# A change to a kernel

A Trainium2 kernel in raw Bass. Each change is traced through the code before it is run; then its result is given, and at the end why.

## The inputs

From the reference program:

~~~python
D_MODEL = 1024
BATCH = 1
SEQ = 512
DEPTH = 2
DEC_BATCH = 8
DEC_SEQ = 4
PAST_LEN = 4096
PAGE_SIZE = 128
N_MIXERS = 2
N_GLA = (DEPTH + 1) // 2
N_HGRN = DEPTH // 2
CHUNK = 64
GLA_HEADS = 4
GLA_KEY_DIM = D_MODEL // 2
GLA_VAL_DIM = D_MODEL
GLA_DK = GLA_KEY_DIM // GLA_HEADS
GLA_DV = GLA_VAL_DIM // GLA_HEADS
GLA_GATE_RANK = 16
GLA_GATE_NORM = 16.0
HGRN_EXPAND = 128
HGRN_HEADS = D_MODEL // HGRN_EXPAND
HGRN_F_DIM = D_MODEL
HGRN_I_DIM = D_MODEL
HGRN_DF = HGRN_F_DIM // HGRN_HEADS
HGRN_DI = HGRN_I_DIM // HGRN_HEADS
D_FF = 2816
PLE_DIM = 256
RMS_EPS = 1e-6
kernel_name = 'hybrid_gla_hgrn2_macaron_step'
_drawn_inputs = setup_inputs
def setup_inputs(seed: int = 0) -> dict:
    key = jax.random.key(seed)
    ks = iter(jax.random.split(key, 40))
    nrm = lambda shape, scale: jax.random.normal(next(ks), shape, jnp.float32) * scale
    gain = lambda shape: 1.0 + nrm(shape, 0.02)
    D = D_MODEL
    gla_in_w = 2 * GLA_KEY_DIM + 2 * GLA_VAL_DIM + GLA_GATE_RANK
    hgrn_in_w = 2 * HGRN_F_DIM + 2 * HGRN_I_DIM
    return {
        'x_prompt': nrm((BATCH, SEQ, D), 1.0),
        'x_sample': nrm((DEC_BATCH, DEC_SEQ, D), 1.0),
        'state_gla': nrm((N_GLA, DEC_BATCH, GLA_HEADS, GLA_DK, GLA_DV), 0.5),
        'state_hgrn': nrm((N_HGRN, DEC_BATCH, HGRN_HEADS, HGRN_DF, HGRN_DI), 0.5),
        'p_prompt': nrm((DEPTH, BATCH, SEQ, PLE_DIM), 1.0),
        'p_sample': nrm((DEPTH, DEC_BATCH, DEC_SEQ, PLE_DIM), 1.0),
        'ffn1_norm': gain((DEPTH, D)),
        'ffn1_w_gu': nrm((DEPTH, D, 2 * D_FF), D ** -0.5),
        'ffn1_w_down': nrm((DEPTH, D_FF, D), D_FF ** -0.5),
        'mix_norm': gain((DEPTH, D)),
        'gla_w_in': nrm((N_GLA, D, gla_in_w), D ** -0.5),
        'gla_w_gk_up': nrm((N_GLA, GLA_GATE_RANK, GLA_KEY_DIM), GLA_GATE_RANK ** -0.5),
        'gla_b_gk': nrm((N_GLA, GLA_KEY_DIM), 0.1),
        'gla_gn': gain((N_GLA, GLA_DV)),
        'gla_w_out': nrm((N_GLA, GLA_VAL_DIM, D), GLA_VAL_DIM ** -0.5),
        'hgrn_w_in': nrm((N_HGRN, D, hgrn_in_w), D ** -0.5),
        'hgrn_gn': gain((N_HGRN, HGRN_DI)),
        'hgrn_w_out': nrm((N_HGRN, HGRN_I_DIM, D), HGRN_I_DIM ** -0.5),
        'hgrn_lower_bounds': nrm((DEPTH, HGRN_F_DIM), 0.1),
        'ffn2_norm': gain((DEPTH, D)),
        'ffn2_w_gu': nrm((DEPTH, D, 2 * D_FF), D ** -0.5),
        'ffn2_w_down': nrm((DEPTH, D_FF, D), D_FF ** -0.5),
        'ple_norm': gain((DEPTH, D)),
        'ple_w_gate': nrm((DEPTH, D, D), D ** -0.5),
        'ple_w_proj': nrm((DEPTH, PLE_DIM, D), PLE_DIM ** -0.5),
        'final_norm': gain((D,)),
    }
def setup_inputs(seed=0):
    import zlib
    import numpy as np
    out = dict(_drawn_inputs(seed))
    spreads = {}
    factors = {'ffn1_norm': 3.729,
     'gla_gn': 15.034,
     'hgrn_gn': 57.296,
     'ffn2_norm': 6.566,
     'ple_norm': 64.0,
     'final_norm': 7.773}
    for name, (base, spread) in spreads.items():
        noise = np.random.default_rng([zlib.crc32(name.encode()), seed]).standard_normal(out[name].shape)
        drawn = base * np.exp(spread * noise) if base else spread * noise
        out[name] = __import__('jax').numpy.asarray(drawn.astype(out[name].dtype))
    for name, factor in factors.items():
        out[name] = (out[name] * factor).astype(out[name].dtype)
    return out
~~~

## The kernel

This version passes the check below. Parts that the changes do not touch are left out, as marked.

~~~python
from contextlib import ExitStack
import concourse.bass as bass
from concourse import mybir
ALU = mybir.AluOpType
ACT = mybir.ActivationFunctionType
F32 = mybir.dt.float32
F32R = mybir.dt.float32r
U32 = mybir.dt.uint32
P = 128
D = 1024
KT_D = D // P
T_PROMPT = 512
N_SEQ, T_SEQ = 8, 4
T_SAMPLE = N_SEQ * T_SEQ
T = T_PROMPT + T_SAMPLE
# ... lines 16 to 22 left out
ROW_GN = 9 * KT_D
# ... lines 24 to 39 left out
LASTTILE = T - P
SROW = P - T_SAMPLE
# ... lines 42 to 64 left out
        self.gi = gi
        self.gla = gi < 2
# ... lines 67 to 103 left out
V_BANKS = [0, 1, 2, 3, 7]
# ... lines 105 to 108 left out
def _build(nc, a, o, ctx):
    def sb(name, shape, dt=F32, where=ctx):
        return where.enter_context(nc.sbuf_tensor(name, shape, dt))
    ps = ctx.enter_context(nc.psum_tensor("ps", [P, 8, 512], F32))
# ... lines 113 to 120 left out
    ones = sb("ones", [P, P])
# ... lines 122 to 128 left out
    rstd = sb("rstd", [P, T])
    rstdT = sb("rstd_tok", [P, 5])
    ssq = sb("ssq", [P, T])
    tG = sb("t_gate", [P, T])
    tU = sb("t_up", [P, T])
    DEC = sb("decay_chunk", [P, 4, NCH])
    DECS = sb("decay_seq", [P, 4, N_SEQ])
# ... lines 136 to 160 left out
    with ExitStack() as region:
        Q = sb("q", [P, 4 * T], F32, region)
        K = sb("k", [P, 4 * T], F32, region)
        G = sb("gate_sum", [P, 4 * T], F32, region)
        V = sb("v_tok", [P, 5, VCOLS], F32, region)
        AT = sb("attn", [P, 16, P], F32, region)
# ... lines 167 to 172 left out
    with ExitStack() as region:
        for nm, w in (("al_q", 4 * T), ("al_k", 4 * T), ("al_g", 4 * T), ("al_v", 5 * VCOLS), ("al_at", 16 * P),
                      ("al_ats", 4 * T_SAMPLE), ("al_og", KT_D * T)):
# ... lines 176 to 179 left out
        ST = sb("states", [P, 4, VCOLS], F32, region)
    with ExitStack() as region:
        for nm, w in (("al3_q", 4 * T), ("al3_k", 4 * T), ("al3_g", 4 * T), ("al3_v", 5 * VCOLS), ("al3_at", 16 * P),
                      ("al3_ats", 4 * T_SAMPLE)):
# ... lines 184 to 196 left out
    ROWS = rstd[0:VROWS, 0:P]
# ... lines 198 to 200 left out
    gn = vecs[:, ROW_GN:ROW_GN + 3]
    bgk = vecs[:, ROW_BGK:ROW_BGK + 4]
    lbr = vecs[:, ROW_LB:VROWS].rearrange("p (l m) -> p l m", m=KT_D)
    names = (
        "raw0 raw1 raw2 raw3 hi_made lo_made mm_units pc masks_made const_dma x_in w_gkup_in p_in s0_in out_y "
        "out_state dve_const pool_const ident_made x_turned h_done uh_done sq_done u_done ssq_added norm_mm "
# ... lines 207 to 211 left out
        "kd_turned kds_turned vec_turned vec_made kd_out u_mm s_made kmask_made us_mm snew_made o_mm os_mm "
        "sq_mm sq_out ks_made seqmask_made os_out o_out osq_made var_mm var_ln ors_made og_pre og_silu og_made og_made_p out_hi out_lo ple_t ple_sig "
        "p_turned p_feat p_hi p_lo p_out ple_mm ple_x u_free y_even y_made y_turned ssq_turned y_out_a y_out_v"
# ... lines 215 to 234 left out
    KTS = tU[:, 0:P]
    QTS = tU[:, P:2 * P].rearrange("p (i t) -> p i t", i=2)
    SQ = G[:, 2 * T:2 * T + 1024].rearrange("p (i n) -> p i n", i=2)
    O2 = K[:, :].rearrange("p (j t) -> p j t", j=4)
# ... lines 239 to 244 left out
    def odd_chunks(ap, step=1):
        return view(ap, P if step == 1 else 2 * P - 1, [(2 * P, 2), (step, P)])
    def chunk_of(t, x):
        return t[:, x * P:(x + 1) * P]
    def prompt_of(t, h):
        return t[:, h * T_PROMPT:(h + 1) * T_PROMPT]
    def sample_of(t, gr, h):
        t0 = gr.NH * T_PROMPT + h * T_SAMPLE
        return t[:, t0:t0 + T_SAMPLE]
    def samples(t, gr):
        return t[:, gr.NH * T_PROMPT:gr.NH * T]
# ... lines 256 to 270 left out
    DK, EQ = EX[:, 0:2 * T], EX[:, 2 * T:4 * T]
    def p_sample_col(kt):
        return HALF + 32 + kt * T_SAMPLE
    T3, T2, T1, T4 = range(4)
    S3, S1, S2, S4 = range(4)
    P7 = ssq[:, 0:HALF]
# ... lines 277 to 283 left out
        return 16 * (n // RING + 1 + (NK // 2) * sum(n >= START["ffn", f] + UP_UNITS for f in range(4)))
    def half_slot(w, base, h, n=1):
        return w[:, (base + h // 2) % RING, (h % 2) * 512:(h % 2) * 512 + n * 512]
    def nth(F, per, k, i):
        return per * (NK * F + k) + i
# ... lines 289 to 294 stand in the diff
        def load_unit(base, i, j, src, nkt, width):
            n = base + j
            slot = n % RING
            if n >= RING:
                sp.wait_ge(s["lo_made"], n - RING + 1)
            sp.dma_start(RAW[:, slot, 0:nkt * width].rearrange("p (k n) -> p k n", k=nkt), src)\
              .then_inc(raw_sem[slot], 16)
        def cols(w, k0, k1, c0, n):
            v = w.rearrange("(k p) n -> p k n", p=P)
            return v[:, k0:k1, bass.ds(c0, n)]
        def ffn(F):
            l, base = F // 2, START["ffn", F]
            gu, dn = w_gu[F % 2][l], w_dn[F % 2][l]
            for j in range(UP_UNITS):
                load_unit(base, 0, j, cols(gu, 0, KT_D, (j // 2) * P + (j % 2) * F_FF, P), KT_D, P)
            for k in range(NK):
# ... lines 311 to 315 left out
                for slot, c0 in ((g, 0), (u, F_FF)):
                    sp.dma_start(RAW[:, slot, :].rearrange("p (k n) -> p k n", k=KT_D), cols(gu, 0, KT_D, c0 + (k + PLAIN) * P, P))\
                      .then_inc(raw_sem[slot], 16)
            for m in range(KT_D):
                for u, (k0, k1) in enumerate(DOWN_KT):
                    if m == 0 and u in (0, 2):
                        sp.wait_ge(s["sums_made"], nth(F, 3, NK - 2 + u // 2, 3))
                    load_unit(base + UP_UNITS, 0, m * 3 + u, cols(dn, k0, k1, m * P, P), k1 - k0, P)
        def token_loads():
            sp.dma_start(XIN[:, 0:4, :], a["x_prompt"][0].rearrange("(c p) d -> p c d", p=P)).then_inc(s["x_in"], 16)
            sp.dma_start(XIN[0:T_SAMPLE, 4, :], a["x_sample"].rearrange("b t d -> (b t) d")).then_inc(s["x_in"], 16)
        def state_loads(gr):
            st = a["state_gla"] if gr.gla else a["state_hgrn"]
# ... lines 329 to 336 left out
        def store_states(gr):
            out_p = o["gla_p"] if gr.gla else o["hgrn_p"]
            out_s = o["gla_s"] if gr.gla else o["hgrn_s"]
# ... lines 340 to 347 left out
        def mix_sources(gr):
            w = a["gla_w_in"][0] if gr.gla else a["hgrn_w_in"][0]
            q0 = gr.h0 * P
            k0 = (512 if gr.gla else 1024) + gr.h0 * P
            v0 = (1024 if gr.gla else 2048) + gr.g * VCOLS
            g0 = (2048 if gr.gla else 3072) + gr.g * VCOLS
            qs, ks = [q0 + P * h for h in range(gr.NH)], [k0 + P * h for h in range(gr.NH)]
            feats = ([3088 - P] if gr.has_r else []) + (qs + ks if gr.gla else ks + qs)
            gates = [(cols(w, 0, KT_D, g0 + P * t, P), KT_D, P) for t in range(4)]
            return [(cols(w, 0, KT_D, c, P), KT_D, P) for c in feats] + gates[:1] + \
                [(cols(w, 2 * u, 2 * u + 2, v0, VCOLS), 2, VCOLS) for u in range(4)] + gates[1:]
        def out_sources(l):
            w = (a["gla_w_out"] if l == 0 else a["hgrn_w_out"])[0]
            return [(cols(w, 0, KT_D, m * P, P), KT_D, P) for m in range(KT_D)]
        def mixer(l):
            groups = GROUPS[2 * l:2 * l + 2]
            n = groups[0].start
            for i, src in enumerate([mix_sources(groups[0]), mix_sources(groups[1]), out_sources(l)]):
                for j, (ap, nkt, width) in enumerate(src):
# ... lines 367 to 372 left out
        def ple(l):
            n = START["ple", l]
            for i, m in enumerate(PLE_ORDER):
                if m is None:
                    u = i - 2
                    load_unit(n + i, 0, 0, cols(a["ple_w_proj"][l], 0, 2, u * 512, 512), 2, 512)
                else:
                    load_unit(n + i, 0, 0, cols(a["ple_w_gate"][l], 0, KT_D, m * P, P), KT_D, P)
                if i == 3:
                    sp.wait_ge(s["h_done"], 8 * (4 * l + 3) + 8)
                    sp.dma_start(PIN[:, 0:4, :], a["p_prompt"][l, 0].rearrange("(c p) d -> p c d", p=P)).then_inc(s["p_in"], 16)
                    sp.dma_start(PIN[0:T_SAMPLE, 4, :], a["p_sample"][l].rearrange("b t d -> (b t) d")).then_inc(s["p_in"], 16)
# ... lines 385 to 391 left out
        for c in range(5):
# ... lines 393 to 395 left out
            else:
                sp.dma_start(o["y_s"].rearrange("b t d -> (b t) d"), YT[0:T_SAMPLE, 4, :]).then_inc(s["out_y"], 16)
# ... lines 398 to 400 left out
    def _(pe):
# ... lines 402 to 406 left out
        def products(slot, nk, k0, kt_total, bank, xh, xl, m0=0, kw=P, before=None, w0=0, cut=HALF, read=None):
            for k in range(nk):
# ... lines 409 to 411 left out
                for part, (wk, x) in enumerate((("h", xh), ("h", xl), ("l", xh))):
                    for hf, (t0, t1) in enumerate(((0, cut), (cut, T))):
                        mm = pe.matmul(ps[:, bank + hf, 0:t1 - t0], weights(slot, w0 + k, wk, m0, P, kw),
# ... lines 415 to 423 left out
        def norm(e, by_token=False):
            pe.wait_ge(s["ssq_added"], 8 * e + 8)
# ... lines 426 to 428 left out
            if by_token:
                for c in range(5):
                    t0 = c * P if c < 4 else LASTTILE
                    mm = pe.matmul(ps[:, 4, 300 + c:301 + c], ssq[:, t0:t0 + P], ones[:, 0:1], start=True, stop=True)
            mm.then_inc(s["norm_mm"], 1)
        def ffn(F):
# ... lines 435 to 454 left out
            def product(h, xh, xl, bank, start):
                for k in range(KH):
                    for part, (w, x) in enumerate(((WH, xh), (WH, xl), (WL, xh))):
                        mm = pe.matmul(ps[:, bank, 0:HALF], half_slot(w, base, h)[:, k * P:(k + 1) * P], x(k),
                                       start=start and k == 0 and part == 0, stop=k == KH - 1 and part == 2,
                                       skip_group_check=True)
# ... lines 461 to 508 left out
        def feature_tile(gr, j, n):
# ... lines 510 to 538 left out
            products(n % RING, KT_D, 0, KT_D, b, UH, UL,
                     before=wait_u(e) if j == 0 and gr.g == 0 else None,
                     cut=T_PROMPT // 2 if gr.has_r <= j < gr.nfeat else HALF).then_inc(s["mm_units"], 1)
# ... lines 542 to 565 left out
        def values(gr, u, n):
            unit_ready(n)
            for c in range(5):
                t0 = c * P if c < 4 else LASTTILE
# ... lines 570 to 583 left out
        def diagonal(gr):
# ... lines 585 to 588 left out
            if not gr.gla:
# ... lines 590 to 595 left out
        def level(gr, l):
# ... lines 597 to 619 left out
            if l < 2:
                for h in range(NH):
                    mm = pe.matmul(ps[0:T_SAMPLE, 6, (8 + 4 * l + h) * 16:(9 + 4 * l + h) * 16],
                                   KTS[:, h * 32:(h + 1) * 32] if l else sample_of(K, gr, h),
                                   QTS[:, l, h * 16:(h + 1) * 16], start=True, stop=True)
            if l == 0:
                for h in range(NH):
                    mm = pe.matmul(ps[0:T_SAMPLE, 6, h * 32:(h + 1) * 32], sample_of(K, gr, h), sample_of(Q, gr, h),
                                   start=True, stop=True)
            mm.then_inc(s["lvl_mm"], 1)
        def gk(gr, heads):
            for h in heads:
# ... lines 632 to 634 left out
                for hf, (t0, t1) in enumerate(((0, 2 * P), (2 * P, T))):
                    mm = pe.matmul(ps[:, 2 * h + hf, 0:t1 - t0], WUP[:, h * P:(h + 1) * P], RT[:, t0:t1],
                                   start=True, stop=True)
                mm.then_inc(s["gk_mm"], 1)
        def mix(gr):
# ... lines 640 to 656 left out
            for j in range(4):
# ... lines 658 to 661 left out
                for c in range(NCH):
                    pe.matmul(ps[:, 4 + j, c * P:(c + 1) * P], V[:, c, j * P:(j + 1) * P], AT[:, h * NCH + c, :],
                              start=(c == 0), stop=False, skip_group_check=True)
# ... lines 665 to 685 left out
            def inter(j):
                h = j // gr.vt_per_head
                for c in range(1, NCH):
                    mm = pe.matmul(ps[:, 4 + j, c * P:(c + 1) * P], ST[:, c - 1, j * P:(j + 1) * P],
                                   chunk_of(Q, h * NCH + c), start=False, stop=(c == NCH - 1), skip_group_check=True)
# ... lines 691 to 695 left out
            for j in range(4):
                h = j // gr.vt_per_head
                pe.matmul(ps[:, 1, j * 32:(j + 1) * 32], V[0:T_SAMPLE, 4, j * P:(j + 1) * P], ATS[0:T_SAMPLE, h, :],
                          start=(j == 0), stop=False, skip_group_check=True)
            pe.wait_ge(s["sq_out"], gi + 1)
            for j in range(4):
                for i in range(2):
                    mm = pe.matmul(ps[:, 1, j * 32:(j + 1) * 32], SQ[:, i, j * P:(j + 1) * P], SEL[:, i, :],
                                   start=False, stop=(j == 3 and i == 1), skip_group_check=True)
            mm.then_inc(s["os_mm"], 1)
            inter(2)
# ... lines 707 to 714 stand in the diff
                        mm = pe.matmul(dst, ones[:, :], O2[:, h * vt + t, t0:t1], start=(t == 0), stop=(t == vt - 1))
            mm.then_inc(s["var_mm"], 1)
        def sequences(gr, part):
            gi, bs = gr.gi, SEQ_PARTS[part]
            if part == 0:
# ... lines 720 to 769 left out
        def ple(l):
            n = START["ple", l]
            e = 4 * l + 3
            for i, m in enumerate(PLE_ORDER):
# ... lines 774 to 783 left out
                if m == 0:
# ... lines 785 to 787 left out
                    for kt in range(2):
                        for c in range(4):
                            turn_chunk(ps[:, 6 + kt, c * P:(c + 1) * P], PIN[:, c, kt * P:(kt + 1) * P], c)
                        mm = pe.transpose(ps[:, 1, p_sample_col(kt):p_sample_col(kt) + T_SAMPLE],
                                          PIN[0:T_SAMPLE, 4, kt * P:(kt + 1) * P], ident[0:T_SAMPLE, 0:T_SAMPLE])
# ... lines 793 to 804 left out
        def turn(src, m, bank):
            for c in range(4):
                turn_chunk(psf[:, bank * 512 + c * P:bank * 512 + (c + 1) * P], src[:, c, m * P:(m + 1) * P], c)
            return pe.transpose(psf[:, bank * 512 + 4 * P:bank * 512 + 4 * P + T_SAMPLE],
                                src[0:T_SAMPLE, 4, m * P:(m + 1) * P], ident[0:T_SAMPLE, 0:T_SAMPLE])
# ... lines 810 to 831 left out
        def turn_out(c, m):
            cols = P if c < 4 else T_SAMPLE
            pe.wait_ge(s["y_made"], m + 1)
            return pe.transpose(psf[0:cols, (2 * (c % 4)) * 512 + m * P:(2 * (c % 4)) * 512 + (m + 1) * P],
                                YF[:, m, c * P:c * P + cols], ident[:, :])
        for m in range(KT_D):
            for c in range(3):
# ... lines 839 to 850 stand in the diff
                pe.wait_ge(s["ln_done"], N_LN)
            else:
                pe.wait_ge(s["y_out_v"], 1)
            for m in range(KT_D):
                mm = turn_out(c, m)
            mm.then_inc(s["y_turned"], 1)
    @block.scalar
    def _(act):
# ... lines 859 to 868 left out
        def square_out(e, m):
            act.wait_ge(s["h_done"], 8 * e + m + 1)
            act.wait_ge(s["ssq_added"], 8 * e + m - 1)
            act.activation((tG, tU)[m % 2][:, :], H[:, m, :], ACT.Square).then_inc(s["sq_done"], 1)
        def scaled_out(m):
            act.activation(YF[:, m, :], H[:, m, :], ACT.Copy, scale=gain_of(8, m)).then_inc(s["y_even"], 1)
            act.wait_ge(s["y_even"], m + 1)
            act.activation(odd_chunks(YF[:, m, :]), odd_chunks(H[:, m, :], -1), ACT.Copy, scale=gain_of(8, m))\
# ... lines 877 to 879 left out
        def tile_out(e, m, mc):
            act.wait_ge(s["h_done"], m + (8 * e + 1))
            if not isinstance(m, int) or 8 * e + m >= 2:
                act.wait_ge(s["ssq_added"], m + (8 * e - 1))
# ... lines 884 to 888 left out
            act.activation((tG, tU)[mc % 2][:, :], flat_of(H, m), ACT.Square).then_inc(s["sq_done"], 1)
# ... lines 890 to 892 left out
        def norm(e, by_token=False):
# ... lines 894 to 897 left out
            act.activation(halves(rstd[:, :]), pair(4), ACT.Ln, bias=consts[:, 0:1], scale=1.0 / D).then_inc(s["ln_done"], 1)
# ... lines 899 to 902 left out
            act.activation(rstd[:, :], rstd[:, :], ACT.Exp, scale=-0.5).then_inc(s["rstd_done"], 1)
        def ffn(F):
# ... lines 905 to 935 left out
            def part_copy(k, i):
                b = 4 * (k % 2) + i
                act.wait_ge(s["prod_mm"], prod_no(F, k, ("P1", "P6")[i]))
                if k >= 2:
                    act.wait_ge(s["prod_out"], nth(F, 4, k - 2, 4))
                act.activation(ps[:, b + 1, 0:HALF], ps[:, b, 0:HALF], ACT.Copy).then_inc(s["part_copied"], 1)
# ... lines 942 to 946 left out
            def up_out(f):
# ... lines 948 to 951 left out
                act.activation(halves(tU[:, :]), pair(4 * f + 2), ACT.Copy, scale=-1.0).then_inc(s["up_evicted"], 1)
# ... lines 953 to 971 left out
            for i, (t, sign) in enumerate(((T1, -1.0), (T2, -1.0), (T3, 1.0), (T4, -1.0))):
                act.wait_ge(s["diff_u"], 16 * F + 4 * i + 4)
                act.activation(TD[:, t, 0, :], TDF[:, t, 1, :], ACT.Copy, scale=sign).then_inc(s["diff_hi"], 1)
            high_rows(0)
            up_out(0)
            silu(0)
            high_sum2(0)
# ... lines 979 to 988 stand in the diff
                part_copy(k, 1)
                if k + 1 < NK:
                    high_rows(k + 1)
                else:
# ... lines 993 to 1017 left out
        def features(gr):
            n = gr.start
            for j in range(gr.nfeat):
# ... lines 1021 to 1023 left out
                if not gr.gla and j == 4:
                    gate(gr)
                if not gr.gla and j == 6:
                    gate_end(gr)
                if not gr.gla and j == 7:
# ... lines 1029 to 1034 left out
            for kind, j, levels in gr.steps[:-2]:
                ahead(n)
                n += 1
                for lv in levels:
                    if lv == "diag":
                        if not gr.gla:
# ... lines 1041 to 1055 left out
        def queries(gr, h0, h1):
            act.wait_ge(s["feat_out"], gr.feat0 + 4 + h1)
            parts = [Q[:, h0 * T_PROMPT:h1 * T_PROMPT], Q[:, 4 * T_PROMPT + h0 * T_SAMPLE:4 * T_PROMPT + h1 * T_SAMPLE]]
            for q in parts:
                ins = act.activation(q, q, ACT.Silu)
            ins.then_inc(s["q_made"], 1)
        def values_out(gr, tiles):
            act.wait_ge(s["mm_units"], gr.v_unit + 4)
            act.wait_ge(s["rstd_done"], gr.norm + 1)
            for c in tiles:
                if c < 4:
                    ins = act.activation(V[:, c, :], ps[:, V_BANKS[c], :], ACT.Copy, scale=rstdT[:, c:c + 1])
                else:
                    for j in range(REP):
                        ins = act.activation(V[32 * j:32 * j + 32, c, :], ps[SROW:P, V_BANKS[c], :], ACT.Copy,
                                             scale=rstdT[SROW:P, c:c + 1])
                ins.then_inc(s["v_out"], 1)
        def level_queries(gr, l):
# ... lines 1074 to 1082 left out
            for r in range(2):
                ins = act.activation(compact(EQ, gr, L, r), query_half(G, gr, L, r), ACT.Exp, scale=gs)
            ins.then_inc(s["eq_made"], 1)
            if l == 0:
                if gr.gla:
# ... lines 1088 to 1090 left out
                for r in range(2):
                    ins = act.activation(two_chunks(KTb[:, 0, :], gr, L, r), key_half(K, gr, L, r), ACT.Copy)
                ins.then_inc(s["k0_made"], 1)
# ... lines 1094 to 1098 left out
        def level_out(gr, l):
# ... lines 1100 to 1104 left out
            for r in range(2):
                for i in range(64 // L):
                    rows = slice(2 * L * i + L * r, 2 * L * i + L * r + L)
                    ins = act.activation(view(AT[rows], (P if r else L) + 2 * L * i, [(2 * P, 2 * NH), (1, L)]),
                                         view(psf[rows], 512 * b0 + 64 * r + L * i, [(P, 2 * NH), (1, L)]), ACT.Copy)
            ins.then_inc(s["lvl_out"], 1)
        def gate(gr):
            if gr.gla:
# ... lines 1113 to 1142 left out
        def mix(gr):
# ... lines 1144 to 1157 left out
                act.wait_ge(s["kd_turned"], N_KD[gi] + part + 1)
                act.activation(KD[:, 8 * part:8 * part + 8, :].rearrange("p x k -> p (x k)"), psf[:, 0:8 * P], ACT.Copy)\
                   .then_inc(s["kd_out"], 1)
            act.wait_ge(s["feat_out"], gr.feat0 + gr.nfeat + 4)
            act.activation(OG[:, 4 * gr.g:4 * gr.g + 4, :], OG[:, 4 * gr.g:4 * gr.g + 4, :], ACT.Silu).then_inc(s["og_silu"], 1)
# ... lines 1163 to 1172 stand in the diff
            act.wait_ge(s["seqmask_made"], 2)
            for i in range(2):
                act.activation(KM(i)[:, 0:NH * P], ps[:, 0, 0:NH * P], ACT.Copy, scale=seqmask[:, i, 0:1])\
                   .then_inc(s["kmask_made"], 1)
            if gr.g == 1:
# ... lines 1178 to 1183 left out
            act.activation(ORS[:, 0:NH, 0:T_PROMPT], ps[:, 4:4 + NH, :], ACT.Ln, bias=consts[:, 0:1], scale=1.0 / gr.V)\
               .then_inc(s["var_ln"], 1)
            act.activation(ORS[:, 0:NH, T_PROMPT:T], ps[:, 1, P:P + NH * T_SAMPLE].rearrange("p (h t) -> p h t", h=NH),
# ... lines 1187 to 1190 left out
        def out_high(l):
            for j in range(4):
                if j == 0:
                    act.wait_ge(s["og_pre"], 10 * l + 10)
# ... lines 1195 to 1202 left out
        def ple(l):
# ... lines 1204 to 1208 left out
            for i, m in enumerate(PLE_ORDER):
# ... lines 1210 to 1273 left out
        act.activation(rstdT[0:T_SAMPLE, 4:5], ps[0:T_SAMPLE, 6, 4:5], ACT.Ln, bias=consts[0:T_SAMPLE, 0:1], scale=1.0 / D)\
# ... lines 1275 to 1277 left out
        act.activation(rstdT[0:T_SAMPLE, 4:5], rstdT[0:T_SAMPLE, 4:5], ACT.Exp, scale=-0.5).then_inc(s["rstd_done"], 1)
# ... lines 1279 to 1283 left out
    def _(dve):
# ... lines 1285 to 1300 left out
        def ffn(F):
            base, e = START["ffn", F], 2 * F
            t1, t2 = slice(0, HALF), slice(HALF, T)
            def gate_out(f):
# ... lines 1305 to 1308 left out
                dve.tensor_tensor(halves(tG[:, :]), pair(4 * f), halves(rstd[:, :]), ALU.mult).then_inc(s["tg_done"], 1)
            def diffs():
                def td(t, i):
                    return TDF[:, t, 1, i * HALF:(i + 1) * HALF]
                for i in range(KH):
                    dve.wait_ge(s["b11_made"], 4 * F + i + 1)
                    dve.scalar_tensor_tensor(out=td(T1, i), in0=H[:, i, t2], scalar=gains[:, gain_row(e), i:i + 1],
                                             in1=SUM[:, i, 0:HALF], op0=ALU.mult, op1=ALU.subtract).then_inc(s["diff_u"], 1)
                for i in range(KH):
                    dve.wait_ge(s["diff_u"], 16 * F + i + 1)
                    dve.scalar_tensor_tensor(out=td(T2, i), in0=H[:, KH + i, t2], scalar=gains[:, gain_row(e), KH + i:KH + i + 1],
                                             in1=td(T1, i), op0=ALU.mult, op1=ALU.subtract).then_inc(s["diff_u"], 1)
# ... lines 1321 to 1323 left out
                for i in range(KH):
                    dve.scalar_tensor_tensor(out=td(T4, i), in0=H[:, KH + i, t1], scalar=gains[:, gain_row(e), KH + i:KH + i + 1],
                                             in1=td(T2, i), op0=ALU.mult, op1=ALU.subtract).then_inc(s["diff_u"], 1)
# ... lines 1327 to 1333 left out
            def sums(k):
# ... lines 1335 to 1366 left out
            def out11(k):
                dve.wait_ge(s["hid_mul"], NF * F + PLAIN + k)
                dve.wait_ge(s["prod_mm"], prod_no(F, k, "P2"))
                dve.tensor_tensor(tG[:, t1], ps[:, 4 * (k % 2), 0:HALF], rstd[:, t1], ALU.mult).then_inc(s["prod_out"], 1)
            def out22(k):
# ... lines 1372 to 1374 left out
                dve.tensor_tensor(tU[:, t2], ps[:, b + 1, 0:HALF], P7, ALU.add).then_inc(s["prod_out"], 1)
            def out21(k):
                b = 4 * (k % 2)
                dve.wait_ge(s["prod_mm"], prod_no(F, k, "P4"))
                dve.tensor_tensor(tU[:, t1], ps[:, b + 2, 0:HALF], P7, ALU.add).then_inc(s["prod_out"], 1)
            def out12(k):
                dve.wait_ge(s["prod_mm"], prod_no(F, k, "P3"))
                dve.tensor_tensor(tG[:, t2], ps[:, 4 * (k % 2) + 1, 0:HALF], rstd[:, t2], ALU.mult).then_inc(s["prod_out"], 1)
            def last_hidden():
# ... lines 1384 to 1386 left out
                dve.tensor_tensor(HID[:, NF - 1, :], tG[:, :], tU[:, :], ALU.mult).then_inc(s["hid_mul"], 1)
# ... lines 1388 to 1435 left out
            for m in range(KT_D):
# ... lines 1437 to 1441 left out
                dve.scalar_tensor_tensor(out=pair(b), in0=pair(b), scalar=-0.5, in1=halves(rstd[:, :]),
                                         op0=ALU.mult, op1=ALU.mult).then_inc(s["down_scaled"], 1)
# ... lines 1444 to 1446 left out
        def feature_out(gr, j, n, dst, scale=None):
# ... lines 1448 to 1450 left out
            if scale is None:
                dve.tensor_tensor(halves(dst), src, halves(rstd[:, :]), ALU.mult).then_inc(s["feat_out"], 1)
            else:
                dve.scalar_tensor_tensor(out=halves(dst), in0=src, scalar=scale, in1=halves(rstd[:, :]),
                                         op0=ALU.mult, op1=ALU.mult).then_inc(s["feat_out"], 1)
        def head_out(gr, j, n, t, h, scale):
# ... lines 1457 to 1459 left out
            for dst, src, r in ((prompt_of(t, h).rearrange("p (a n) -> p a n", a=2), ps[:, b:b + 2, 0:2 * P], halves(rstd[:, 0:T_PROMPT])),
                                (sample_of(t, gr, h), ps[:, b + 1, 2 * P:2 * P + T_SAMPLE], rstd[:, T_PROMPT:T])):
                if scale is None:
                    ins = dve.tensor_tensor(dst, src, r, ALU.mult)
                else:
                    ins = dve.scalar_tensor_tensor(out=dst, in0=src, scalar=scale, in1=r, op0=ALU.mult, op1=ALU.mult)
            ins.then_inc(s["feat_out"], 1)
# ... lines 1467 to 1474 left out
        def features(gr):
# ... lines 1476 to 1479 left out
            if gr.gi == 1:
                dve.wait_ge(s["x_out"], 4)
                dve.tensor_copy(halves(G[:, 0:2 * T_PROMPT]), OG[:, 6:8, 0:T_PROMPT])
                dve.tensor_copy(halves(samples(G, gr)), OG[:, 6:8, T_PROMPT:T]).then_inc(s["x_made"], 1)
# ... lines 1484 to 1542 left out
        def diagonal(gr):
            dve.wait_ge(s["diag_mm"], gr.gi + 1)
            X = gr.NH * NCH
            dve.tensor_tensor(AT[:, 0:X, :], psf[:, 2048:2048 + X * P].rearrange("p (x n) -> p x n", x=X),
                              ident[:, :].rearrange("p (o n) -> p o n", o=1).to_broadcast([P, X, P]),
                              ALU.mult).then_inc(s["diag_out"], 1)
        def level_out(gr, l):
# ... lines 1550 to 1553 left out
            if l == 0:
                S = T_SAMPLE
                dve.tensor_tensor(ATS[0:S, 0:NH, :], ps[0:S, 6, 0:NH * 32].rearrange("p (x n) -> p x n", x=NH),
                                  ident[0:S, 0:S].rearrange("p (o n) -> p o n", o=1).to_broadcast([S, NH, S]),
                                  ALU.mult).then_inc(s["sdiag_out"], 1)
# ... lines 1559 to 1565 left out
            for r in range(2):
                ins = dve.copy_predicated(query_half(AT, gr, L, r), view(masks[:, l, r, :].bitcast(U32), 0, msk),
                                          compact(psf[:, 512 * b0:512 * b0 + 1024], gr, L, r))
            ins.then_inc(s["lvl_out"], 1)
            if l < 2:
                S = T_SAMPLE
# ... lines 1572 to 1576 left out
        def level_diffs(gr, l):
# ... lines 1578 to 1584 left out
            for r in range(2):
                ins = dve.tensor_tensor(compact(DK, gr, L, r), last_key(G, gr, L, r), key_half(G, gr, L, r), ALU.subtract)
            ins.then_inc(s["diff_made"], 1)
        def level_gates(gr, l):
# ... lines 1589 to 1593 left out
            for r in range(2):
                g2 = query_half(G, gr, L, r)
                ins = dve.tensor_tensor(g2, g2, last_key(G, gr, L, r), ALU.add)
            ins.then_inc(s["gate_made"], 1)
        def level_keys(gr, l):
# ... lines 1599 to 1601 left out
            if not gr.gla:
                dve.wait_ge(s["k_made"], gi - 1)
            dve.wait_ge(s["ek_made"], n1)
            if l == 1:
                dve.wait_ge(s["kt_zero"], gi + 1)
                kts = KTS[:, 0:gr.NH * 32].rearrange("p (n l) -> p n l", l=2 * L)[:, :, 0:L]
                dve.tensor_tensor(kts, sample_blocks(K, gr, L)[0], sample_compact(DK, gr, L), ALU.mult)
            for r in range(2):
                ins = dve.tensor_tensor(two_chunks(KTb[:, l % 2, :], gr, L, r), key_half(K, gr, L, r),
                                        compact(DK, gr, L, r), ALU.mult)
            ins.then_inc(s["kt_made"], 1)
# ... lines 1613 to 1616 left out
        def log_sigmoid(gr):
            gi = gr.gi
            dve.wait_ge(s["gate_ln"], gi + 1)
            if gr.gla:
# ... lines 1621 to 1628 left out
        def gate(gr):
            k = gr.gi - 1
            dve.wait_ge(s["ls_made"], k)
            for h in range(4):
                for g in head_parts(G, gr, h):
                    ins = dve.tensor_scalar(g, g, L1M[:, gr.h0 + h:gr.h0 + h + 1], None, ALU.add)
            ins.then_inc(s["c_made"], 1)
# ... lines 1636 to 1638 left out
        def gate_diff(gr):
            dve.wait_ge(s["c_made"], gr.gi - 1)
            for h in range(4):
                for x, g in zip(head_parts(GX, gr, h), head_parts(G, gr, h)):
                    ins = dve.tensor_scalar(x, g, LLB[:, gr.h0 + h:gr.h0 + h + 1], None, ALU.subtract)
            ins.then_inc(s["gd_made"], 1)
        def gate_end(gr):
# ... lines 1646 to 1648 left out
            for h in range(4):
                for g, x in zip(head_parts(G, gr, h), head_parts(GX, gr, h)):
                    ins = dve.scalar_tensor_tensor(out=g, in0=g, scalar=LLB[:, gr.h0 + h:gr.h0 + h + 1], in1=x,
                                                   op0=ALU.max, op1=ALU.add)
            ins.then_inc(s["gate_made"], 1)
        def mix(gr):
            gi, NH = gr.gi, gr.NH
            if gr.gla:
# ... lines 1657 to 1665 left out
            if gr.gla:
# ... lines 1667 to 1671 left out
            dve.tensor_tensor(K[:, 0:NH * T], K[:, 0:NH * T], EX[:, 0:NH * T], ALU.mult).then_inc(s["kdec_made"], 1)
            dve.wait_ge(s["kdec_made"], gi + 1)
            dve.tensor_copy(KR[:, 0:NH], samples(K, gr).rearrange("p (h o t) -> p h o t", h=NH, o=1)
                            .to_broadcast([P, NH, REP, T_SAMPLE])).then_inc(s["ks_made"], 1)
            dve.wait_ge(s["chunk_exp"], gi + 1)
            dve.tensor_tensor(Q[:, 0:NH * T], Q[:, 0:NH * T], EP[:, 0:NH * T], ALU.mult)\
# ... lines 1678 to 1683 left out
            for c in range(1, NCH):
                dve.wait_ge(s["u_mm"], 4 * gi + c + 1)
                dve.wait_ge(s["s_made"], 4 * gi + c)
                for h in range(NH):
                    hv = slice(h * gr.V, (h + 1) * gr.V)
                    ins = dve.scalar_tensor_tensor(out=ST[:, c, hv], in0=ST[:, c - 1, hv], scalar=DEC[:, h, c:c + 1],
# ... lines 1690 to 1711 stand in the diff
                out_low(gr.layer, 0, 0, 2)
# ... lines 1713 to 1719 stand in the diff
            dve.wait_ge(s["us_mm"], 3 * gr.gi + part + 1)
            for b in SEQ_PARTS[part]:
                for h in range(gr.NH):
                    hv = slice(h * gr.V, (h + 1) * gr.V)
                    ins = dve.scalar_tensor_tensor(out=S0[:, b, hv], in0=S0[:, b, hv], scalar=DECS[:, h, b:b + 1],
                                                   in1=ps[:, US_BANKS[b % 3], hv], op0=ALU.mult, op1=ALU.add)
                ins.then_inc(s["snew_made"], 1)
# ... lines 1727 to 1744 left out
        def ple(l):
            e, n = 4 * l + 3, START["ple", l]
            def residual(m):
                dve.wait_ge(s["ple_sig"], 8 * l + m + 1)
                dve.tensor_tensor(GT[:, m, :], PX[:, m, :], GT[:, m, :], ALU.mult).then_inc(s["ple_x"], 1)
                dve.wait_ge(s["ple_x"], 8 * l + m + 1)
                dve.tensor_tensor(H[:, m, :], H[:, m, :], GT[:, m, :], ALU.add).then_inc(s["h_done"], 1)
            for i, m in enumerate(PLE_ORDER):
# ... lines 1753 to 1755 left out
                if m == 0:
                    dve.wait_ge(s["p_turned"], l + 1)
                    for kt in range(2):
                        dve.tensor_copy(PT[:, kt, 0:T_PROMPT], ps[:, 6 + kt, :]).then_inc(s["p_feat"], 1)
                        dve.tensor_copy(PT[:, kt, T_PROMPT:T], ps[:, 1, p_sample_col(kt):p_sample_col(kt) + T_SAMPLE])\
                           .then_inc(s["p_feat"], 1)
                if m is not None:
# ... lines 1763 to 1773 left out
                    dve.tensor_tensor(halves(GT[:, m, :]), pair(2 * (m % 4)), halves(rstd[:, :]), ALU.mult).then_inc(s["ple_t"], 1)
# ... lines 1775 to 1793 left out
        dve.memset(ones[:, :], 1.0).then_inc(s["dve_const"], 1)
# ... lines 1795 to 1814 left out
        dve.tensor_scalar(lbd[:, 4, :], lbd[:, 0, :], -1.0, None, ALU.mult).then_inc(s["lb_a"], 1)
# ... lines 1816 to 1823 left out
        for l in range(2):
            ffn(2 * l)
            if l == 1:
                bounds()
            for g in range(2):
                features(GROUPS[2 * l + g])
                mix(GROUPS[2 * l + g])
# ... lines 1831 to 1838 stand in the diff
            dve.wait_ge(s["y_turned"], c + 1)
            dve.tensor_scalar(YT[0:rows, c, :], psf[0:rows, 1024 * (c % 4):1024 * (c % 4) + D], rstdT[0:rows, c:c + 1],
                              None, ALU.mult).then_inc(s["y_out_v"], 1)
    @block.gpsimd
    def _(pool):
        def square_in(e, m, mc, first):
            pool.wait_ge(s["sq_done"], m + (8 * e + 1))
            if first:
                pool.tensor_copy(ssq[:, :], (tG, tU)[mc % 2][:, :]).then_inc(s["ssq_added"], 1)
            else:
# ... lines 1849 to 1855 stand in the diff
                if f < PLAIN:
                    pool.wait_ge(s["up_evicted"], PLAIN * F + f + 1)
                else:
                    pool.wait_ge(s["prod_out"], nth(F, 4, f - PLAIN, 4))
                pool.wait_ge(s["silu_done"], NF * F + f + 1)
                pool.tensor_tensor(HID[:, f, :], tG[:, :], tU[:, :], ALU.mult).then_inc(s["hid_mul"], 1)
            squares(2 * F + 1)
        def mix(gr):
# ... lines 1864 to 1870 left out
            if gr.g == 0:
                pool.wait_ge(s["ssq_added"], 8 * gr.norm + 8)
            else:
                pool.wait_ge(s["lvl_mm"], LEVELS * gi)
            pool.memset(tU[:, 0:P], 0.0).then_inc(s["kt_zero"], 1)
            for l in range(LEVELS):
# ... lines 1877 to 1880 left out
                if l == 0:
                    pool.wait_ge(s["feat_out"], gr.feat0 + gr.nfeat)
                    if not gr.gla:
                        pool.wait_ge(s["q_made"], 2 * (gi - 1))
                if l < 2:
                    pool.tensor_tensor(QTS[:, l, 0:NH * 16].rearrange("p (n l) -> p n l", l=L),
                                       sample_blocks(Q, gr, L)[1], sample_compact(EQ, gr, L), ALU.mult)
                for r in range(2):
                    ins = pool.tensor_tensor(compact(QTb[:, l % 2, :], gr, L, r), query_half(Q, gr, L, r),
                                             compact(EQ, gr, L, r), ALU.mult)
# ... lines 1891 to 1897 stand in the diff
        pool.memset(mirror[:, :], 0.0).then_inc(s["pc"], 1)
        pool.memset(masks[:], 1.0).then_inc(s["pc"], 1)
        pool.memset(seqmask[:], 1.0).then_inc(s["pc"], 1)
        pool.memset(SEL[:], 0.0).then_inc(s["pc"], 1)
        pool.memset(consts[:, 0:1], EPS).then_inc(s["pc"], 1)
# ... lines 1903 to 1908 left out
        for l in range(LEVELS):
            L = 1 << l
# ... lines 1911 to 1942 left out
_OUTS = [("y_p", (1, T_PROMPT, D)), ("y_s", (N_SEQ, T_SEQ, D)), ("gla_p", (1, 1, 4, 128, 256)),
# ... lines 1944 to 1960 left out
~~~

## The check

Each version is built for the chip and then run in the instruction-level simulator with its race detector on. The run must end, and the outputs must be finite and agree with the reference within bounds. A version can fail by a data race, a semaphore race, a deadlock, NaN or inf, wrong values, a read of memory that it has not written, or a refusal by the build. The simulator fills memory that was never written with NaN and refuses most reads of bytes that still belong to an earlier tile.

## Change 1, to the kernel above

~~~diff
--- before.py
+++ after.py
@@ -289,6 +289,9 @@
     def prod_no(F, k, i):
         n = 7 * k + {"P1": 0, "P6": 2, "P2": 3, "P7": 4, "P5": 5, "P4": 6, "P3": 8}[i]
         return 7 * NK * F + min(max(n, 1), 7 * NK)
+    SAMPLE_PART = 3
+    def part_no(j):
+        return j + 1 if j < 2 else j + 2
     block = ctx.enter_context(nc.Block())
     @block.sync
     def _(sp):
@@ -707,8 +710,8 @@
             inter(3)
             for h in range(NH):
                 vt = gr.vt_per_head
-                pe.wait_ge(s["osq_made"], 5 * gi + (h + 1) * vt + 1)
-                pe.wait_ge(s["og_pre"], 5 * gi + (h + 1) * vt + 1)
+                pe.wait_ge(s["osq_made"], 5 * gi + max(part_no((h + 1) * vt - 1), SAMPLE_PART))
+                pe.wait_ge(s["og_pre"], 5 * gi + max(part_no(h), SAMPLE_PART))
                 for t0, t1, dst in ((0, T_PROMPT, ps[:, 4 + h, :]),
                                     (T_PROMPT, T, ps[:, 1, P + h * T_SAMPLE:P + (h + 1) * T_SAMPLE])):
                     for t in range(vt):
@@ -839,12 +842,17 @@
                 mm = turn_out(c, m)
                 if m == KT_D - 1:
                     mm.then_inc(s["y_turned"], 1)
-        pe.wait_ge(s["ssq_added"], 8 * 8 + 8)
-        pe.wait_ge(s["ssq_turned"], 1)
-        for c in range(5):
-            cols = P if c < 4 else T_SAMPLE
-            tokens = rstd[:, c // 2 * P:c // 2 * P + P] if c % 2 else ssq[:, c * P:c * P + cols]
-            mm = pe.matmul(ps[0:cols, 6, c:c + 1], tokens, ones[:, 0:1], start=True, stop=True)
+        pe.wait_ge(s["ssq_added"], 8 * 8 + 7)
+        for i, sums in enumerate((ssq, tU)):
+            if i:
+                pe.wait_ge(s["sq_done"], 8 * 8 + 8)
+            pe.wait_ge(s["ssq_turned"], i + 1)
+            for c in range(5):
+                cols = P if c < 4 else T_SAMPLE
+                t0 = (2 * i + c // 2) * P
+                tokens = rstd[:, t0:t0 + P] if c % 2 else sums[:, c * P:c * P + cols]
+                mm = pe.matmul(ps[0:cols, 6, c:c + 1], tokens, ones[:, 0:1], start=(i == 0 and c == 0), stop=(i == 1 and c == 4),
+                               skip_group_check=True)
         mm.then_inc(s["norm_mm"], 1)
         for c in range(3, 5):
             if c == 3:
@@ -979,10 +987,10 @@
             high_sums(0)
             for k in range(NK):
                 high_corner(k)
+                part_copy(k, 0)
                 if k == 0:
                     up_out(1)
                     silu(1)
-                part_copy(k, 0)
                 high_sum4(k)
                 if k:
                     silu(k + PLAIN - 1)
@@ -1163,10 +1171,11 @@
             act.wait_ge(s["sq_mm"], gi + 1)
             act.wait_ge(s["dec_made"], 2 * gi + 2)
             act.activation(SQ, ps[:, 2:4, :], ACT.Copy).then_inc(s["sq_out"], 1)
-            act.wait_ge(s["os_mm"], gi + 1)
-            act.activation(O2[:, :, T_PROMPT:T], ps[:, 1, 0:P].rearrange("p (j t) -> p j t", j=4), ACT.Square)\
-               .then_inc(s["osq_made"], 1)
             for j in range(4):
+                if j == 2:
+                    act.wait_ge(s["os_mm"], gi + 1)
+                    act.activation(O2[:, :, T_PROMPT:T], ps[:, 1, 0:P].rearrange("p (j t) -> p j t", j=4), ACT.Square)\
+                       .then_inc(s["osq_made"], 1)
                 act.wait_ge(s["o_mm"], 4 * gi + j + 1)
                 act.activation(O2[:, j, 0:T_PROMPT], ps[:, 4 + j, :], ACT.Square).then_inc(s["osq_made"], 1)
             act.wait_ge(s["os_mm"], gi + 1)
@@ -1690,22 +1699,25 @@
                                                    in1=ps[:, c % 2, hv], op0=ALU.mult, op1=ALU.add)
                 ins.then_inc(s["s_made"], 1)
             dve.wait_ge(s["og_silu"], gi + 1)
-            dve.wait_ge(s["os_mm"], gi + 1)
-            dve.wait_ge(s["osq_made"], 5 * gi + 1)
             og4 = OG[:, 4 * gr.g:4 * gr.g + 4, :]
             o_s = ps[:, 1, 0:P].rearrange("p (j t) -> p j t", j=4)
             step = gr.vt_per_head
-            for j in range(step):
-                col = j if gr.gla else 2
-                og = og4[:, j::step, T_PROMPT:T]
-                ins = dve.scalar_tensor_tensor(out=og, in0=og, scalar=gn[:, col:col + 1], in1=o_s[:, j::step, :],
-                                               op0=ALU.mult, op1=ALU.mult)
-            ins.then_inc(s["og_pre"], 1)
+            def sample_part():
+                dve.wait_ge(s["os_mm"], gi + 1)
+                dve.wait_ge(s["osq_made"], 5 * gi + SAMPLE_PART)
+                for j in range(step):
+                    col = j if gr.gla else 2
+                    og = og4[:, j::step, T_PROMPT:T]
+                    ins = dve.scalar_tensor_tensor(out=og, in0=og, scalar=gn[:, col:col + 1], in1=o_s[:, j::step, :],
+                                                   op0=ALU.mult, op1=ALU.mult)
+                ins.then_inc(s["og_pre"], 1)
             for j in range(4):
+                if j == 2:
+                    sample_part()
                 col = j % 2 if gr.gla else 2
                 og = og4[:, j, 0:T_PROMPT]
                 dve.wait_ge(s["o_mm"], 4 * gi + j + 1)
-                dve.wait_ge(s["osq_made"], 5 * gi + j + 2)
+                dve.wait_ge(s["osq_made"], 5 * gi + part_no(j))
                 dve.scalar_tensor_tensor(out=og, in0=og, scalar=gn[:, col:col + 1], in1=ps[:, 4 + j, :],
                                          op0=ALU.mult, op1=ALU.mult).then_inc(s["og_pre"], 1)
             if gr.g == 1:
@@ -1713,7 +1725,7 @@
                 out_low(gr.layer, 1, 2, 4)
             for j in range(2):
                 og = OG[:, 4 * gr.g + j, :]
-                dve.wait_ge(s["og_pre"], 5 * gi + j + 2)
+                dve.wait_ge(s["og_pre"], 5 * gi + SAMPLE_PART)
                 dve.wait_ge(s["ors_made"], N_HEADS[gi] + j // gr.vt_per_head + 1)
                 dve.tensor_tensor(og, og, ORS[:, j // gr.vt_per_head, :], ALU.mult).then_inc(s["og_made"], 1)
         def sequences(gr, part):
@@ -1831,8 +1843,10 @@
             out_proj(l)
             ffn(2 * l + 1)
             ple(l)
-        dve.wait_ge(s["ssq_added"], 8 * 8 + 8)
+        dve.wait_ge(s["ssq_added"], 8 * 8 + 7)
         dve.tensor_copy(rstd[:, 0:2 * P].rearrange("p (a t) -> p a t", a=2), odd_chunks(ssq[:, :], -1)).then_inc(s["ssq_turned"], 1)
+        dve.wait_ge(s["sq_done"], 8 * 8 + 8)
+        dve.tensor_copy(rstd[:, 2 * P:4 * P].rearrange("p (a t) -> p a t", a=2), odd_chunks(tU[:, :], -1)).then_inc(s["ssq_turned"], 1)
         dve.wait_ge(s["rstd_done"], 10)
         for c in (0, 2, 4):
             rows = P if c < 4 else T_SAMPLE
@@ -1849,7 +1863,7 @@
                 pool.wait_ge(s["ssq_added"], m + 8 * e)
                 pool.tensor_tensor(ssq[:, :], ssq[:, :], (tG, tU)[mc % 2][:, :], ALU.add).then_inc(s["ssq_added"], 1)
         def squares(e):
-            for m in range(KT_D):
+            for m in range(KT_D if e < 8 else KT_D - 1):
                 square_in(e, m, m, m == 0)
         def ffn(F):
             for f in range(NF - 1):
@@ -1891,7 +1905,7 @@
                 ins.then_inc(s["qt_made"], 1)
             for j in (2, 3):
                 og = OG[:, 4 * gr.g + j, :]
-                pool.wait_ge(s["og_pre"], 5 * gi + j + 2)
+                pool.wait_ge(s["og_pre"], 5 * gi + part_no(j))
                 pool.wait_ge(s["ors_made"], N_HEADS[gi] + j // gr.vt_per_head + 1)
                 pool.tensor_tensor(og, og, ORS[:, j // gr.vt_per_head, :], ALU.mult).then_inc(s["og_made_p"], 1)
         pool.memset(ident[:, :], 0.0).then_inc(s["pc"], 1)
~~~

### Trace

1. The hunks in order.
 - Helpers: `SAMPLE_PART = 3`, and `part_no(j)` gives 1, 2, 4, 5.
 - PE mix tail: new thresholds on `osq_made` and `og_pre` before the variance matmuls into banks 4+h and bank 1.
 - PE final norm: two accumulating passes over `ssq` and `tU` into bank 6, columns 0..4.
 - ScalarE ffn: `part_copy(k, 0)` moves ahead of `up_out(1)`/`silu(1)` at k == 0.
 - ScalarE mix: the sample square moves between j=1 and j=2.
 - VectorE mix: the sample part moves to the same place; the `og_pre` threshold before `og_made` changes.
 - VectorE end: `ssq_added` 71, a second turn from `tU` into `rstd[:, 256:512]`.
 - GpSimd: `squares(8)` stops at m=6; `og_pre` threshold is `part_no(j)`.

2. Counting in the mix. ScalarE increments `osq_made` in the order j=0 (1), j=1 (2), sample (3), j=2 (4), j=3 (5). VectorE increments `og_pre` as j=0 (1), j=1 (2), sample (3), j=2 (4), j=3 (5). `part_no` matches both. VectorE waits `osq_made` 1, 2, 3, 4, 5 in turn, so it never reads bank 4+j or bank 1 while ScalarE squares that bank.

3. Can the order deadlock? PE issues the os matmuls after `pe.wait_ge(s["sq_out"], gi + 1)`; ScalarE raises `sq_out` before its j loop. ScalarE j=0,1 need `o_mm` 1, 2. Then it needs `os_mm`, which PE raises just before `inter(2)`. j=2,3 follow `inter(2)`, `inter(3)`. The exact placing of `inter(0)` and `inter(1)` is left out, but the printed `mm.then_inc(s["os_mm"], 1)` does not depend on any square. No cycle shows.

4. Are the early squares safe in `O2`, which is `K`? They write columns 0:512 and 544:1056 before `os_mm`. The os matmuls read V, ATS, SQ (in G) and SEL, none in K. For GLA, columns 1024:1056 are sample keys, read by the VectorE copy into `KR` (`ks_made`). That copy precedes the state recurrence on VectorE, and the inter matmuls consume ST from that recurrence, so `o_mm` implies it through the `s_made` chain (the PE wait itself is left out). The transposes of K were consumed by ScalarE itself, under `kd_turned`, earlier in its stream. That suspicion falls away.

5. Variance matmuls. GLA (NH=2, vt=2): h=0 waits `osq_made` max(2,3)=3, h=1 waits 5; it reads O2 tiles 0,1 then 2,3 plus samples, all covered. HGRN (vt=1): waits 3, 3, 4, 5 for tiles 0..3, covered. Overwriting bank 4+h needs VectorE's read j=h done: `max(part_no(h), SAMPLE_PART)` gives 3, 3, 4, 5, covering it. Bank 1 sample columns are rewritten only after both sample readers, by count 3 on each semaphore.

6. A weakened wait: for GLA the last `og_pre` wait was 5 and is now 3, so VectorE may still read banks 6 and 7 when PE moves on. Does later PE work touch them too early? For group 1 the following output projection takes the high part of its last four tiles from `out_high`, which waits `og_pre` 10; the waits of its earlier matmuls are left out. For group 0 the next feature tiles and the sequence banks have left-out waits. The printed code shows no unguarded write there, so this remains a risk without a finding.

7. `og_made`. VectorE j=0,1 wait `og_pre` 3: both prompt parts (1, 2) and the sample part are in. GpSimd j=2,3 wait 4 and 5: prompt part plus sample. `sample_part` uses `step` and `gr` from the enclosing function, all defined earlier; its HGRN column is 2 and its slices are unchanged.

8. The ffn move. `part_copy(0, 0)` waits `prod_no(F, 0, "P1")`, the first product, reads bank 0 and writes bank 1. At k == 0 those are f=0's gate banks. `up_out(1)` reads `pair(6)`, banks 6 and 7, so the moved copy crosses no bank with it. Could P1(0) depend on `up_out(1)` or `silu(1)`? VectorE's `out11(0)` waits `hid_mul` NF·F+PLAIN and P2, so it follows P1. P1's own weight and bank waits are left out. It writes only bank 0, which f=0's gate read frees; no printed line ties it to f=1's eviction.

9. Final sum of squares. ScalarE's m=7 square writes `(tG, tU)[7 % 2]` = `tU`, raising `sq_done` to 72, after `ssq_added` 70 (m=5, the last `tU` reader). GpSimd adds m=0..6, ending `ssq_added` at 71. VectorE and PE wait 71, so no printed wait asks for 72 any more; `norm(e)` asks 8e+8 only for e below 8. ScalarE's left-out tail cannot be checked. The missing term is supplied by pass i=1.

10. Indices: `odd_chunks(ssq, -1)` writes chunks 1 and 3 reversed into `rstd` 0:128 and 128:256; from `tU` into 256:384 and 384:512. `t0 = (2 * i + c // 2) * P` gives 0, 128 for i=0 and 256, 384 for i=1. `rstd` has 544 columns. Pass 1 waits `sq_done` 72 and `ssq_turned` 2, both before reading `tU` and the new half of `rstd`. The last readers of `rstd` in ple are VectorE's `ple_t` multiplies, which VectorE knows complete from its `ple_sig` wait in `residual(KT_D - 1)`.

11. Accumulation in bank 6. Only (i=0, c=0) has start; it writes 128 partitions, so it clears the bits of the whole bank in all four quadrants. The Trainium skill's PSUM page states that a later matmul without `first_mm` overwrites where bits are clear and adds where set. Columns c=1..4 therefore overwrite in pass 0 and add in pass 1; c=0 adds too. Each c has its own column, so quadrant-wide bits do no harm. No transpose intervenes: turn-out tiles c=0..2 use banks 0..5 and c=3 comes after `ln_done`.

12. With the wait lowered to 71, can bank 6 still be under read for ple tile m=7 (`pair(6)`)? `ssq_turned` 1 is issued by VectorE after all of `ple(1)`, and PE has passed `y_made` 8 in `turn_out`. Both orderings close it. ScalarE reads bank 6 after the single `norm_mm` on the last matmul.

13. Weighing: no printed line yields a fault. The riskiest new access is the bank-6 accumulation and its `tU` read, closed by `pe.wait_ge(s["sq_done"], 8 * 8 + 8)` and the single start. The residual doubt is the GLA `og_pre` wait now at 3 with left-out PE waits, where a race over banks 6 and 7 would be the likeliest failure. The forecast is a pass.

Verdict before the run: it passes the check (chance of passing: 77 in 100).

### Result

The version failed with a data race.

~~~text
PsumBankConflict: PSUM bank conflict (core 0): PE WRITE(ps) and the earlier DVE READ(ps) both use PSUM bank 6, partitions 0-31, and nothing orders them: the earlier instruction is DVE instruction #469 and engine PE is only synchronized with DVE instructions through #468.
Prior Instruction I-24226 : DVE TensorScalarPtr wait:S[osq_made]>=4 out=[dt.float32@out_gate_set+1088:[[4352, 128], [1, 512]]] in=[dt.float32@out_gate_set+1088:[[4352, 128], [1, 512]], dt.float32@vectors_set+72:[[95, 128], [1, 1]], dt.float32@ps_set+3072:[[4096, 128], [1, 512]]] op0=AluOpType.mult reverse0=False op1=AluOpType.mult reverse1=False apply_transpose=False is_tensor_scalar_addr=False is_scalar_tensor_tensor=True is_tensor_tensor_scan=False negate_second_output=False  update:S[og_pre]++1
Current Instruction I-4874 :  PE Matmult out=[dt.float32@ps_set+3072:[[4096, 128], [1, 256]]] in=[dt.float32@v_tok_set+83968:[[2560, 32], [1, 256]], dt.float32@gate_sum_set+70720:[[2176, 32], [1, 128]]] start_tensor_calc=True stop_tensor_calc=True tile_size=(32, 128) tile_position=(32, 0) 
~~~

## Trying a fix

Step 6 found it. With `gi` 0, DVE #469 (`osq_made` >= 4) is prompt part j=2; `max(part_no(1), SAMPLE_PART)` is 3, reaching only #468. PE then overwrites bank 6. The `og_pre` wait must cover the head's last tile, giving 5, which also protects bank 7.

~~~diff
--- before.py
+++ after.py
@@ -712,5 +712,5 @@
                 vt = gr.vt_per_head
                 pe.wait_ge(s["osq_made"], 5 * gi + max(part_no((h + 1) * vt - 1), SAMPLE_PART))
-                pe.wait_ge(s["og_pre"], 5 * gi + max(part_no(h), SAMPLE_PART))
+                pe.wait_ge(s["og_pre"], 5 * gi + max(part_no((h + 1) * vt - 1), SAMPLE_PART))
                 for t0, t1, dst in ((0, T_PROMPT, ps[:, 4 + h, :]),
                                     (T_PROMPT, T, ps[:, 1, P + h * T_SAMPLE:P + (h + 1) * T_SAMPLE])):
~~~

For GLA the waits become 3 and 5, so all VectorE reads of banks 4 to 7 precede the later PE writes; the HGRN counts stay 3, 3, 4, 5. No deadlock should follow, because VectorE reaches 5 from `o_mm` and `osq_made`, neither of which needs the variance matmuls. The remaining risk is a second fault in the final sums or the moved `part_copy`, where some waits are left out. Chance of passing: 84 in 100.

The patched version passed the check.

The run confirms that the race is gone; the patched version was not run on a chip. The patch cures the fault. It gives up an overlap: the h=1 variance matmuls, which write banks 5 and 1, again wait, as they did before change 1, for VectorE's reads of banks 6 and 7. So "must cover the head's last tile" is too strong: a wait for 5 after `mm.then_inc(s["var_mm"], 1)` would give later PE writes the same order.

## Why change 1 failed

The Trainium skill's PSUM page decides it: a TensorE write and a VectorE read on one bank and quadrant at once raise `PSUM_COLLISION`, and colliding reads return wrong data. Before the change the threshold `5 * gi + (h + 1) * vt + 1` came to 5 for the last GLA head and held PE until VectorE's reads of banks 6 and 7 were done. A run on the chip would go wrong whenever the two overlap, and also if the write landed before the read, since both take columns 0 to 255 of bank 6; how often either would happen was not measured.

The trace in hindsight. Step 6 went wrong in its conclusion. It saw the `og_pre` wait drop from 5 to 3 and named the two banks, then closed with "this remains a risk without a finding", resting on waits not printed; step 13 turned that into a pass. The assumption was that some other wait held PE back.

The printed pair of lines gave the signal: the `osq_made` wait counts tiles, `part_no((h + 1) * vt - 1)`, while the `og_pre` wait counted heads, `part_no(h)`, although both old lines used `(h + 1) * vt + 1`. The variance matmuls alone, writing banks 4, 5 and 1 for GLA, never needed 5, so the old value could also be guarding later PE writes. The printed VectorE read of `ps[:, US_BANKS[b % 3], hv]` shows that state products land in PSUM too, which made the dropped order worth chasing.

Step 5 is loosely worded: the variance matmuls write bank 1 from column 128 on, not the columns that the sample readers use, so the clash there is by bank. Step 3 puts the os matmuls after the `sq_out` wait; those that read `ATS` are printed before it, and only those that read `SQ` follow it. Its argument about deadlock does not turn on this.

To carry over. When a reordering rewrites semaphore thresholds, evaluate old and new values for every head and tile count, and list the instructions that each value covers. Where an access is no longer covered, treat any later conflicting access by the waiting engine, in PSUM one to the same bank and quadrant, as unguarded until another order is shown.
